# A change to a kernel

A Trainium2 kernel in raw Bass. Each change is traced through the code before it is run; then its result is given, and at the end why.

## The inputs

From the reference program:

~~~python
D_MODEL = 2048
BATCH = 1
SEQ = 256
DEPTH = 1
CHUNK = 64
D_CONV = 1024
CONV_WIDTH = 31
N_HEADS = 16
HEAD_DIM = 64
D_ATTN = N_HEADS * HEAD_DIM
IDX_HEADS = 16
IDX_DIM = 64
TOPK_MAX = 256
Q_BLOCK = 128
N_BRANCH = 2
D_FF = -(-8 * D_MODEL // (3 * 256)) * 256
EPS = 1e-6
SZ_GLU = 2 * D_CONV
SZ_IQ = IDX_HEADS * IDX_DIM
SZ_GATE = N_BRANCH * D_MODEL
OFF_1 = SZ_GLU
OFF_2 = OFF_1 + D_ATTN
OFF_3 = OFF_2 + D_ATTN
OFF_4 = OFF_3 + D_ATTN
OFF_5 = OFF_4 + SZ_IQ
OFF_6 = OFF_5 + IDX_DIM
OFF_7 = OFF_6 + IDX_HEADS
D_IN = OFF_7 + SZ_GATE
MIX_WIDTH = D_MODEL
ATTN_WIDTH = MIX_WIDTH // 2
CONV_WIDTH_2 = MIX_WIDTH - ATTN_WIDTH
N_HEADS_2 = 8
HEAD_DIM_2 = ATTN_WIDTH // N_HEADS_2
QK_DIM = HEAD_DIM_2 // 2
CONV_K = 3
D_FF_2 = ((8 * D_MODEL + 3 * 256 - 1) // (3 * 256)) * 256
N_BUCKETS = 32
MAX_DISTANCE = 128
NORM_EPS = 1e-6
SUBLN_EPS = 1e-5
IN_COLS = 3 * ATTN_WIDTH + 3 * CONV_WIDTH_2
_drawn_inputs = setup_inputs
def setup_inputs(seed=0):
    out = dict(first_inputs(seed))
    for name, value in second_inputs(seed + 1).items():
        if name != "x":
            out[name + "_2"] = value
    return out
def setup_inputs(seed=0):
    import zlib
    import numpy as np
    out = dict(_drawn_inputs(seed))
    spreads = {}
    factors = {'b_conv_ln': 5.285,
     'g_post_ffn': 2.715,
     'lambda_q2_2': 8.0,
     'lambda_k2_2': 8.0,
     'lambda_q1_2': 8.0,
     'lambda_k1_2': 8.0,
     'subln_gain_2': 2.93}
    for name, (base, spread) in spreads.items():
        noise = np.random.default_rng([zlib.crc32(name.encode()), seed]).standard_normal(out[name].shape)
        drawn = base * np.exp(spread * noise) if base else spread * noise
        out[name] = __import__('jax').numpy.asarray(drawn.astype(out[name].dtype))
    for name, factor in factors.items():
        out[name] = (out[name] * factor).astype(out[name].dtype)
    return out
~~~

## The kernel

This version passes the check below. Parts that the changes do not touch are left out, as marked.

~~~python
from collections import namedtuple
import numpy as np
import concourse.bass as bass
from concourse import mybir
T = 256
D = 2048
KW = 31
FCUT = [(0, 24), (24, 20)]
NRAW = 4
NSPL = 3
AHEAD = 2
ACTK = 24
# ... lines 13 to 33 left out
        self.kind, self.j, self.x, self.st = kind, j, x, st
        self.first, self.last, self.apart, self.by = first, last, apart, by
        self.p0 = self.p1 = None
        self.emptied = []
        self.before = None
class Plan:
    def __init__(self):
        self.units, self.pieces, self.chunks = [], [], []
        self.ada_at, self.mark = {}, {}
        self.later, self.owed, self.turn = [], 0.0, 0
        self.ada_no = {}
        self.count = {"ACT": 0, "DVE": 0}
        self.last_of = {}
    def ada(self, queue, n):
        for tag in [queue.pop(0) for _ in range(min(n, len(queue)))]:
            self.ada_no[tag] = len(self.ada_no) + 1
            self.ada_at.setdefault(len(self.pieces), []).append(len(self.units))
            self.units.append(Unit("ada", "w_ada", (tag[0] * 16 + tag[1]) * 128 * 2048, 4, 512, tag, self.ada_no[tag]))
    def chunk(self, kind, j, x, by, st=None, first=True, last=True, apart=False, evictions=2):
# ... lines 53 to 55 left out
        ch = Chunk(kind, j, x, st, first, last, apart, by)
        ch.before = self.last_of.get(st) if first else None
# ... lines 58 to 64 left out
    def mm(self, ch, src, off, kt, n, k0, share=0.0):
        for half in range(2):
            h = kt // 2
            ch.p1 = len(self.pieces)
            ch.p0 = ch.p1 if ch.p0 is None else ch.p0
            self.pieces.append(Piece(len(self.units), half, h, n, ch, range(k0 + half * h, k0 + half * h + h)))
        self.units.append(Unit("mm", src, off, kt, n, None, None))
        self.owed += share
        if self.owed >= 1:
            self.owed -= 1
            self.ada(self.later, 1)
    def three(self, chs, src, blocks):
        order = [(ch, half) for half in range(2) for ch in chs]
        for i, c in enumerate(blocks):
            for half in range(2):
# ... lines 80 to 82 left out
                self.pieces.append(Piece(len(self.units), half, 2, 512, ch, range(2 * h, 2 * h + 2)))
            self.units.append(Unit("mm", src, c * 4 * 128 * 2048, 4, 512, None, None))
            yield i
# ... lines 86 to 91 stand in the diff
    p = Plan()
    early = [(w, c) for c in range(16) for w in (1, 0)]
    p.later += [(2, c) for c in range(16)]
# ... lines 95 to 128 left out
    for j in range(4):
        p.cols(p.chunk("wo", j, "mix", "DVE", apart=j == 3), "w_o", j, range(4), 4, 0.9)
    assert not p.later
    p.later += [(5, c) for c in range(16)]
# ... lines 133 to 140 stand in the diff
        p.cols(p.chunk("v2", j, "g0", "ACT"), "w_in_2", 4 + j, range(4), 4)
    p.here("conv2")
    for j in range(2):
        p.cols(p.chunk("gatec2", j, "g0", "ACT"), "w_in_2", 8 + j, range(4), 4)
# ... lines 145 to 147 left out
    for c in (0, 2):
        two = []
# ... lines 150 to 156 left out
    p.here("end")
    return p
def plan_ffn(p, layer, ext):
# ... lines 160 to 165 stand in the diff
            p.cols(ch, "w_up" + ext, f0 // 4 + c, range(4), 4, 0.25)
        p.here(f"down{layer}{part}")
        for j in range(4):
# ... lines 169 to 177 left out
    def one(self, *step):
        self.n += 1
        assert self(*step)[1] == self.n, (step, self.n)
        return self.sem, 1
class Waits:
    def __init__(self, engine):
        self.engine, self.passed = engine, {}
    def wait_ge(self, sem, value):
        if self.passed.get(sem.name, 0) < value:
            self.passed[sem.name] = value
            self.engine.wait_ge(sem, value)
class Lane:
    def __init__(self):
        self.jobs, self.n = [], 0
    def begin(self, slot, job):
        self.n += 1
        self.jobs.append([slot, self.n, job])
    def slot(self, s):
        for job in sorted(j for j in self.jobs if j[0] <= s):
            try:
                while job[0] <= s:
                    job[0] = s + next(job[2])
            except StopIteration:
                self.jobs.remove(job)
def build(nc, A):
# ... lines 203 to 212 left out
    P = make_plan()
    M = P.mark
    NP = len(P.pieces)
    def sb(name, shape, dt=f32):
        return nc.alloc_sbuf_tensor(name, [128] + shape, dt)
    X = sb("X", [2, D])
# ... lines 219 to 221 left out
    HTh = sb("HTh", [16, T], f32r)
    HTl = sb("HTl", [16, T], f32r)
    GT = sb("GT", [D])
    ident = sb("ident", [128])
# ... lines 226 to 230 left out
    MA = sb("MA", [2, 16])
    MB = sb("MB", [2, 16])
# ... lines 233 to 268 left out
    stg = [at(f"stg{i}", 75776 + 2048 * i, [512]) for i in range(6)]
# ... lines 270 to 281 left out
    RR = SUMS[:, 56:60]
    GROW = at("GROW", 75776 + 2048 * 6, [128])
    assert P0 + 75776 + 2048 * 6 + 512 <= nc.sbuf_usable_end
    bank = [nc.alloc_psum_tensor(f"bank{i}", [128, 512], f32) for i in range(6)]
    both = nc.alloc_psum_tensor("bank67", [128, 2, 512], f32)
    bank += [both[:, 0, :], both[:, 1, :]]
    spare = [0]
    def cols(n):
        spare[0] += n
        assert spare[0] <= 256
        return STT[:, spare[0] - n:spare[0]]
# ... lines 293 to 295 left out
    rr_res = [cols(2) for _ in range(4)]
    rr_mod = cols(2)
    xx, xm_sum, mm_sum, lin = [cols(2) for _ in range(4)]
    xm, mm = cols(8), cols(8)
    junk = PR0[:, :, :].rearrange("p a b -> p (a b)")
    def vec(name, i=0, n=1):
        a, m = vl[name]
        return VECS[:, a + i:a + i + n]
    def r32(ap):
        return ap.bitcast(f32)
    def tri(ap, a):
        return ap.rearrange("p (a b) -> p a b", a=a)
    def cs(j):
        return slice(j * 512, j * 512 + 512)
    def tk(t):
        return slice(t * 128, t * 128 + 128)
    def pair(ap, c):
        return ap[:, c:c + 2, :].rearrange("p a b -> p (a b)")
    S = nc.alloc_semaphore
    raw_in = [S(f"raw{i}_in") for i in range(NRAW)]
    vec_in, lam_in, c_in, row_in, grow_out, rb_in, rd_out, scr_in, bt_in, out_done = [
        S(n) for n in ("vec_in", "lam_in", "c_in", "row_in", "grow_out", "rb_in", "rd_out", "scr_in", "bt_in", "out_done")]
    x_in = [S(f"x{i}_in") for i in range(2)]
    hi_done, lo_done, pe_done, pe_t0 = [S(n) for n in ("hi_done", "lo_done", "pe_done", "pe_t0")]
    emptied = {"ACT": S("act_emptied"), "DVE": S("dve_emptied")}
    ada_done = S("ada_done")
    def steps(name, items):
        return Steps(nc, name, items)
    R = range
# ... lines 325 to 327 left out
    ada_mod = steps("ada_mod", [(4, j) for j in R(4)])
    gr_dve = steps("gr_dve", list(R(2)))
    gr_pe = steps("gr_pe", list(R(2)))
    gr_act = steps("gr_act", list(R(2)))
# ... lines 332 to 356 left out
    ON_ACT = [j % 4 != 3 for j in R(KW)]
# ... lines 358 to 366 left out
    mt_dve = steps("mt_dve", [(j, t) for j in R(4) for t in R(2)])
    sq_act = [steps(f"sq{n}_act", [(j, t) for j in R(4) for t in R(2)]) for n in R(4)]
    late = [(3, 0), (3, 1)]
    times = [steps(f"times{n}_dve", [(j, t) for j in R(3) for t in R(2)] + late) for n in R(4)]
# ... lines 371 to 378 stand in the diff
                                             "mmean0", "msum1", "mmean1", "minv0", "minv1"]))
    res_dve.append(steps("res3_dve", ["sum0", "mean0", "inv0", (0, 0), (1, 0), "sum1", "mean1", (2, 0), "inv1", *TQ[3:]]))
    res_act = [
        steps("res0_act", ["root0", "mroot0", "root1", "mroot1"]),
        steps("res1_act", ["root0", "root1", *QT, "mroot0", "mroot1"]),
        steps("res2_act", ["root0", "root1", *QT, "mroot0", "mroot1"]),
        steps("res3_act", ["root0", "root1"])]
# ... lines 386 to 395 stand in the diff
    f_dve = [steps(f"f{n}_dve", f_items) for n in R(2)]
    TJ2 = [(n, j, t) for n in ("q", "k") for j in R(2) for t in R(2)]
    TJ2 += [("u", 0, 0), ("u", 0, 1), ("g", 0, 0), ("g", 0, 1), ("u", 1, 0), ("u", 1, 1), ("g", 1, 0), ("g", 1, 1)]
    t2_pe = steps("t2_pe", TJ2)
    t2_act = steps("t2_act", [x for x in TJ2 if x[0] != "g"])
    gated = steps("gated_dve", [x for x in TJ2 if x[0] == "g"])
# ... lines 402 to 404 left out
    dif_dve = [steps(f"dif{t}_dve", [(k, g) for g in R(4) for k in
                                     ("l0", "l1", "l2", "l3", "max", "rec", "lm0", "a0", "w0", "lm1", "a1", "w1")]
                     + ["mean", "inv", "norm", "ev0", "lo0", "ev1", "lo1"]) for t in R(2)]
    c2_dve = steps("c2_dve", ["pad", *[(j, c) for c0 in (0, 4) for j in R(3) for c in R(c0, c0 + 4)], "mean", "inv",
# ... lines 409 to 411 left out
    ends = {ch.p1: ch for ch in P.chunks if ch.last}
    aparts = [ch for ch in P.chunks if ch.apart]
    final = {"wo": 0, "out2c": 2}
    last_of = dict(zip((ch.p1 for ch in aparts), range(4)))
    def chunk_of(kind, j):
        return next(ch for ch in P.chunks if ch.kind == kind and ch.j == j and ch.last)
    def empty(kind, j, t):
        ch = chunk_of(kind, j)
# ... lines 420 to 424 left out
    def ada_of(which, c):
        return ada_done, P.ada_no[(which, c)]
    def flat(i):
        return raw[i % NRAW][:, :, :].rearrange("p a b -> p (a b)")
    def piece_aps(p):
        pc = P.pieces[p]
        n = pc.kt * pc.n
        return flat(pc.unit)[:, pc.half * n:pc.half * n + n], whi[p % NSPL][:, 0:n], wlo[p % NSPL][:, 0:n]
# ... lines 433 to 439 stand in the diff
            w.wait_ge(*att_act[0]("hi", k // 2))
            w.wait_ge(*att_act[1]("hi", k // 2))
        elif x == "ct":
# ... lines 443 to 448 stand in the diff
            w.wait_ge(*part_act[1](k))
        elif x == "f1":
            w.wait_ge(*part_act[2](k))
        elif x == "at2":
            w.wait_ge(*dif_act[0](f"hi{k // 4}"))
            w.wait_ge(*dif_act[1](f"hi{k // 4}"))
        elif x == "ct2":
# ... lines 456 to 462 stand in the diff
            w.wait_ge(*att_dve[0]("lo", k // 2))
            w.wait_ge(*att_dve[1]("lo", k // 2))
        elif x == "ct":
# ... lines 466 to 471 stand in the diff
            w.wait_ge(*g_dve[1](k))
        elif x == "f1":
            w.wait_ge(*g_dve[2](k))
        elif x == "at2":
            w.wait_ge(*dif_dve[0](f"lo{k // 4}"))
            w.wait_ge(*dif_dve[1](f"lo{k // 4}"))
        elif x == "ct2":
            w.wait_ge(*c2_dve("lo", k // 2 * 2))
# ... lines 480 to 497 left out
    SUM0 = 163
    def conv_slot(n):
# ... lines 500 to 505 stand in the diff
    def part_before(n, q):
        return 4 * (q - 2) + 3
# ... lines 508 to 550 left out
    def tensor(e):
        w = Waits(e)
        lane = Lane()
        def transposes(dst, src, n):
            for r in R(n):
# ... lines 556 to 561 stand in the diff
            xh, xl = XS[ch.x]
            w.wait_ge(hi_done, s + 1)
            if s == ch.p0 and ch.before:
                w.wait_ge(emptied[ch.before.by], ch.before.emptied[-1])
            if ch.kind == "kiwi":
                o = bank[2 * ch.st][0:80, 0:T]
                for ps in R(3):
                    if ps == 2:
# ... lines 570 to 578 stand in the diff
                return
            if ch.apart and s == ch.p1 - 1:
                half(s, 0)
                return
            if ch.apart and s == ch.p1:
                half(s, 0).then_inc(pe_t0, 1)
                half(s - 1, 1).then_inc(pe_done, 1)
                half(s, 1).then_inc(pe_done, 1)
# ... lines 587 to 602 stand in the diff
                             (lo if ps == 2 else hi)[:, j * 512:j * 512 + 512],
# ... lines 604 to 609 stand in the diff
            for j in R(4):
                e.matmul(bank[j][:, :], ones[0:1, :], CROW[0:1, cs(j)], start=True, stop=True).then_inc(*pro_pe.one(j))
        def xt(c):
            if c >= 4:
                w.wait_ge(*xt_act(c - 4))
            for j in R(4):
                cc, t = c + j // 2, j % 2
                w.wait_ge(x_in[t], 16)
                w.wait_ge(*pro_act(f"dg{t}"))
# ... lines 619 to 672 left out
        def attend(t):
            nk = 128 * (t + 1)
            bs = [bank[7]] if t == 0 else [bank[6], bank[5]]
# ... lines 676 to 724 left out
        def mix_t(j, t):
            b = bank[6 + t]
            w.wait_ge(*mix_dve("add", j, t))
            if j:
                w.wait_ge(*mt_dve(j - 1, t))
            else:
                w.wait_ge(*cv_dve("inv"))
# ... lines 732 to 785 stand in the diff
                w.wait_ge(*(gated(*TJ2[i - 1]) if TJ2[i - 1][0] == "g" else t2_act(*TJ2[i - 1])))
            else:
                w.wait_ge(*g_dve[1](11))
                w.wait_ge(*part_act[1](11))
# ... lines 790 to 869 left out
        lane.begin(SUM0, conv_sums())
        for j in R(4):
# ... lines 872 to 887 stand in the diff
        def copy(dst, src, scale=1.0):
            return e.activation(dst, src, ACT.Copy, scale=scale)
        def split(p):
            src, hi, lo = piece_aps(p)
            arrived(w, P.pieces[p].unit)
            if p >= NSPL:
                w.wait_ge(pe_done, p - NSPL + 1)
            copy(hi, src).then_inc(hi_done, 1)
        def square(junk, src, out):
            return e.activation(junk, src, ACT.Square, accum_out=out)
        def evict(ch, ts=R(2)):
            for t in ts:
# ... lines 900 to 946 left out
                elif ch.kind == "gate":
# ... lines 948 to 952 left out
                    e.activation(SG[:, t, :], B[:, :], ACT.Silu,
                                 scale=RR[:, 2 + t:3 + t] if n else 1.0).then_inc(emptied["ACT"], 1)
# ... lines 955 to 1136 left out
        def root(n, ap, after, name):
            w.wait_ge(*after)
            e.activation(ap, ap, ACT.Sqrt).then_inc(*res_act[n].one(name))
# ... lines 1140 to 1149 left out
        def row_squares(j, t):
            w.wait_ge(*rows_of(0, j, t))
            if (j, t) == (0, 0):
                w.wait_ge(*cv_dve("norm", 1))
            else:
                w.wait_ge(*mm_act(*JT[JT.index((j, t)) - 1]))
            e.activation(junk[:, 0:512], FO[:, t, cs(j)], ACT.Square, scale=D ** -0.5,
                         accum_out=mm[:, 4 * t + j:4 * t + j + 1]).then_inc(*mm_act.one(j, t))
# ... lines 1158 to 1168 left out
            xt_copy(14)
            yield 1
        def sqrt_table():
# ... lines 1172 to 1216 stand in the diff
            w.wait_ge(*f_turn[n](part, c, 15))
            if c == 0:
                w.wait_ge(pe_done, M[f"ffn{n}{part}"])
            copy(ACTh[:, 4 * c:4 * c + 4, :], FT[:, :, :]).then_inc(*f_act[n].one(part, c))
            yield 1
        def t2_job(i):
            name, j, t = TJ2[i]
            w.wait_ge(*t2_pe(name, j, t))
            dst, skip = {"q": (qT, 0), "k": (kT, 0), "u": (u2T, 2)}[name]
            copy(dst[:, 4 * j:4 * j + 4, skip + t * 128:skip + t * 128 + 128], tri(bank[4][:, :], 4)).then_inc(
                *t2_act.one(name, j, t))
            yield 1
# ... lines 1229 to 1290 left out
        e.activation(rr1, ss1, ACT.Sqrt, bias=eps1, scale=1.0 / D).then_inc(*pro_act.one("root"))
# ... lines 1292 to 1321 left out
        for n in R(2):
            lane.begin(GT_SLOT[n] + 1, gate_row(n))
        for j in R(3):
# ... lines 1325 to 1360 stand in the diff
        M_, A_, S_ = ALU.mult, ALU.add, ALU.subtract
        def stt(dst, a, s, b, op0, op1):
            return e.scalar_tensor_tensor(dst, a, s, b, op0, op1)
        def low(p):
            src, hi, lo = piece_aps(p)
            w.wait_ge(hi_done, p + 1)
            e.tensor_tensor(lo, src, r32(hi), S_).then_inc(lo_done, 1)
        def ada(i):
            which, c = P.units[i].tag
            layer = which // 3
            out = (MB, MA, GTC)[which % 3][:, layer, c:c + 1]
            src = flat(i)
            arrived(w, i)
            w.wait_ge(*pro_act("csil", 3))
            w.wait_ge(vec_in, 16)
            e.tensor_tensor_reduce(src, src, CB[:, :], 1.0, vec("bada", which * 16 + c), M_, A_, out).then_inc(ada_done, 1)
# ... lines 1377 to 1403 left out
                e.tensor_tensor(HTl[:, c, :], xT[:, c, :], r32(HTh[:, c, :]), S_).then_inc(*fh_dve.one("lo", c))
# ... lines 1405 to 1415 left out
                e.tensor_tensor(dst, src, GPB[:, cs(j)], M_).then_inc(emptied["DVE"], 1)
            else:
                e.tensor_tensor(src, src, GPB[:, cs(j)], M_).then_inc(*times[n].one(j, t))
        def late(n, t):
            if n in (0, 2):
                times_row(n, 3, t, bank[2 * chunk_of("wo" if n == 0 else "out2c", 3).st + t][:, :])
            else:
                times_row(n, 3, t, FO[:, t, cs(3)])
        def evict(ch, ts=R(2)):
# ... lines 1425 to 1431 left out
                    e.tensor_tensor(VV[:, t, 0:512] if (j, n) == (3, 6) else pt, B, pt, A_).then_inc(emptied["DVE"], 1)
# ... lines 1433 to 1461 left out
                    e.tensor_tensor(FO[:, t, cs(j)], B, FO[:, t, cs(j)], A_).then_inc(emptied["DVE"], 1)
# ... lines 1463 to 1581 left out
            e.tensor_scalar(stg[5][:, 0:T], bank[7][:, 0:T], 1.0 / 1024, EPS, M_, A_).then_inc(*cv_dve.one("mean"))
# ... lines 1583 to 1592 left out
                e.tensor_tensor(CTl[:, c, :], cv[:, c, :], r32(CTh[:, c, :]), S_).then_inc(*cv_dve.one("lo", c))
# ... lines 1594 to 1606 left out
        def add(n, q, t):
            src = (FO, FO, FO2, FO)[n]
            w.wait_ge(*res_dve[n](f"inv{t}"))
            w.wait_ge(*rows_of(n, q, t))
            if n == 0:
                w.wait_ge(x_in[t], 32)
            else:
                w.wait_ge(*res_dve[n - 1](q, t))
            stt(X[:, t, cs(q)], src[:, t, cs(q)], rr_res[n][:, t:t + 1], X[:, t, cs(q)], M_, A_).then_inc(
                *res_dve[n].one(q, t))
        def mean(n, out, k, t, after, name):
            w.wait_ge(*after)
            e.tensor_reduce(out, SUMS[:, 8 * k + 4 * t:8 * k + 4 * t + 4], AX.X, A_).then_inc(
                *res_dve[n].one(f"{name}sum{t}"))
            w.wait_ge(*res_dve[n](f"{name}sum{t}"))
            e.tensor_scalar(out, out, 1.0 / D, EPS, M_, A_).then_inc(*res_dve[n].one(f"{name}mean{t}"))
        def inverse(n, out, t, name):
            w.wait_ge(*res_act[n](f"{name}root{t}"))
            e.reciprocal(out, out).then_inc(*res_dve[n].one(f"{name}inv{t}"))
        def cross(j, t):
            w.wait_ge(*rows_of(0, j, t))
            w.wait_ge(x_in[t], 32)
            if (j, t) != (0, 0):
                w.wait_ge(*xm_dve(*JT[JT.index((j, t)) - 1]))
            e.tensor_tensor_reduce(junk[:, 512:1024], X[:, t, cs(j)], FO[:, t, cs(j)], 2.0 / D, 0.0, M_, A_,
                                   xm[:, 4 * t + j:4 * t + j + 1]).then_inc(*xm_dve.one(j, t))
        def cross_job(j):
            if j == 0:
                e.tensor_scalar(xx, ss1, 1.0 / D, EPS, M_, A_).then_inc(*xx_dve.one("mean"))
# ... lines 1636 to 1638 left out
        def square_mean(t):
            rd, c = res_dve[0], slice(t, t + 1)
            w.wait_ge(*xm_dve(3, t))
            e.tensor_reduce(xm_sum[:, c], xm[:, 4 * t:4 * t + 4], AX.X, A_).then_inc(*rd.one(f"xsum{t}"))
            w.wait_ge(*mm_act(3, t))
            e.tensor_reduce(mm_sum[:, c], mm[:, 4 * t:4 * t + 4], AX.X, A_).then_inc(*rd.one(f"msum{t}"))
            w.wait_ge(*rd(f"inv{t}"))
            w.wait_ge(*rd(f"msum{t}"))
            stt(lin[:, c], mm_sum[:, c], rr_res[0][:, c], xm_sum[:, c], M_, A_).then_inc(*rd.one(f"lin{t}"))
            w.wait_ge(*rd(f"lin{t}"))
            w.wait_ge(*xx_dve("mean"))
# ... lines 1650 to 1691 stand in the diff
                    w.wait_ge(*m_dve("full", c + 1))
                    e.tensor_tensor(pair(HTl, c), sg[:, :], r32(pair(HTh, c)), S_).then_inc(*m_dve.one("lo", c))
# ... lines 1694 to 1718 stand in the diff
                inverse(n, RR[:, 2 * n - 2 + t:2 * n - 1 + t], t, "m")
        def turned(n, part, c, ops):
            before = f_items.index((part, c)) - 1
            for t in R(2):
                w.wait_ge(*empty("up", (n, part, c), t))
            if before >= 0:
                w.wait_ge(*f_act[n](*f_items[before]))
                w.wait_ge(*f_dve[n](*f_items[before]))
# ... lines 1727 to 1775 left out
            e.tensor_scalar(sums, sums, 1.0 / 128, 1e-5, M_, A_).then_inc(*dd.one("mean"))
# ... lines 1777 to 1819 left out
        def conv2():
            w.wait_ge(*c2_pe("sum"))
            w.wait_ge(*t2_pe("u", 1, 1))
            e.tensor_scalar(stg[2][:, 0:T], bank[7][:, 0:T], 1.0 / 1024, EPS, M_, A_).then_inc(*c2_dve.one("mean"))
# ... lines 1824 to 1882 left out
        for j in R(2):
            lane.begin(M["conv2"] + 24 * j + 19, taps(4 * j))
            for t in R(2):
# ... lines 1886 to 1899 stand in the diff
                    if s == 2:
                        for _ in first_h(1):
                            pass
# ... lines 1903 to 1909 stand in the diff
    def gpsimd(e):
        w = Waits(e)
        e.memset(ident[:, :], 0.0).then_inc(*pro_pool.one("zero"))
        w.wait_ge(*pro_pool("zero"))
        e.affine_select(out=ident[:, :], in_=ident[:, :], compare_op=ALU.not_equal, fill=1.0, base=0,
                        pattern=[[-1, 128]], channel_multiplier=1).then_inc(*pro_pool.one("ident"))
# ... lines 1916 to 1938 left out
def arrays_of(inp):
    g = {k: np.asarray(v) for k, v in inp.items()}
    w_in = g["w_in"][0]
    vec = {
# ... lines 1943 to 1965 left out
    blocks = out["w_in"].reshape(-1, 128, 4, 512)
    a, b, c = [blocks[4 * i].copy() for i in FIRST[:3]]
    for i, two in zip(FIRST[:3], [(a[:, :2], b[:, :2]), (c[:, :2], a[:, 2:]), (b[:, 2:], c[:, 2:])]):
        blocks[4 * i] = np.concatenate(two, axis=1)
    out["w_kiwi"] = w_in[:, 6144:6224].reshape(16, 128, 80).transpose(1, 0, 2).reshape(-1)
    out["w_in_2"] = tiles(g["w_in_2"][0])
# ... lines 1972 to 1994 left out
~~~

## The check

Each version is built for the chip and then run in the instruction-level simulator with its race detector on. The run must end, and the outputs must be finite and agree with the reference within bounds. A version can fail by a data race, a semaphore race, a deadlock, NaN or inf, wrong values, a read of memory that it has not written, or a refusal by the build. The simulator fills memory that was never written with NaN and refuses most reads of bytes that still belong to an earlier tile.

## Change 1, to the kernel above

~~~diff
--- before.py
+++ after.py
@@ -86,6 +86,10 @@
     def cols(self, ch, src, c, kgs, nkg, share=0.0):
         for i, g in enumerate(kgs):
             self.mm(ch, src, (c * nkg + g) * 128 * 2048, 4, 512, 4 * i, share)
+    def two(self, chs, srcs, nkg):
+        for g in range(nkg):
+            for ch, (src, c) in zip(chs, srcs):
+                self.mm(ch, src, (c * nkg + g) * 128 * 2048, 4, 512, 4 * g)
     def here(self, name):
         self.mark[name] = len(self.pieces)
 def make_plan():
@@ -133,8 +137,7 @@
     plan_ffn(p, 0, "")
     assert not p.later
     p.here("in2")
-    for j in range(2):
-        p.cols(p.chunk("q2", j, "g0", "ACT"), "w_in_2", j, range(4), 4)
+    p.two([p.chunk("q2", j, "g0", "ACT") for j in range(2)], [("w_in_2", j) for j in range(2)], 4)
     for j in range(2):
         p.cols(p.chunk("k2", j, "g0", "ACT"), "w_in_2", 2 + j, range(4), 4)
     for j in range(2):
@@ -160,6 +163,11 @@
     for part, (f0, fn) in enumerate(FCUT):
         p.here(f"ffn{layer}{part}")
         for c in range(fn // 4):
+            if part == 0 and c == 0:
+                chs = [p.chunk("gate", (layer, 0, 0), f"f{layer}", "ACT"), p.chunk("up", (layer, 0, 0), f"f{layer}", "DVE")]
+                p.two(chs, [("w_gate" + ext, 0), ("w_up" + ext, 0)], 4)
+                p.owed += 1.0
+                continue
             ch = p.chunk("gate", (layer, part, c), f"f{layer}", "ACT")
             p.cols(ch, "w_gate" + ext, f0 // 4 + c, range(4), 4)
             ch = p.chunk("up", (layer, part, c), f"f{layer}", "DVE")
@@ -371,8 +379,8 @@
     QT = [(q, t) for q in R(4) for t in R(2)]
     TQ = [(q, t) for t in R(2) for q in R(4)]
     JT = QT
-    res_dve = [steps("res0_dve", ["sum0", "mean0", "inv0", "xsum0", "msum0", "lin0", "quad0", (0, 0), "minv0", "dg0",
-                                  "sum1", "mean1", "inv1", "xsum1", "msum1", "lin1", "quad1", (0, 1), "minv1", "dg1",
+    res_dve = [steps("res0_dve", ["sum0", "mean0", "inv0", "xsum0", "msum0", "lin0", "quad0", (0, 0), "minv0", "xs0",
+                                  "sum1", "mean1", "inv1", "xsum1", "msum1", "lin1", "quad1", (0, 1), "minv1", "xs1",
                                   *QT[2:]])]
     for n in (1, 2):
         res_dve.append(steps(f"res{n}_dve", ["sum0", "mean0", "inv0", (0, 0), "sum1", "mean1", "inv1", *QT[1:], "msum0",
@@ -386,10 +394,15 @@
     xx_dve = steps("xx_dve", ["mean"])
     xm_dve = steps("xm_dve", [(j, t) for j in R(4) for t in R(2)])
     mm_act = steps("mm_act", [(j, t) for j in R(4) for t in R(2)])
-    part_pe = [steps(f"part{n}_pe", list(R(0, 16, 2))) for n in R(3)]
-    part_act = [steps(f"part{n}_act", list(R(16))) for n in R(3)]
-    m_dve = steps("m_dve", [s for c in R(0, 16, 2) for s in (("full", c), ("full", c + 1), ("lo", c))])
-    g_dve = [None] + [steps(f"g{n}_dve", list(R(16))) for n in (1, 2)]
+    q0_pe = [steps(f"q0{n}_pe", list(R(2))) for n in R(3)]
+    q0_act = [steps(f"q0{n}_act", [(c, t) for t in R(2) for c in R(4)]) for n in R(3)]
+    q0_dve = [steps("q00_dve", [("hi", 0, 0), ("hi", 2, 0), ("lo", 0), ("hi", 0, 1), ("hi", 2, 1), ("lo", 1)])]
+    q0_dve += [steps(f"q0{n}_dve", [("lo", c, t) for t in R(2) for c in R(4)]) for n in (1, 2)]
+    xs_act = steps("xs_act", [(q, t) for q in R(1, 4) for t in R(2)])
+    part_pe = [steps(f"part{n}_pe", list(R(4, 16, 2))) for n in R(3)]
+    part_act = [steps(f"part{n}_act", list(R(4, 16))) for n in R(3)]
+    m_dve = steps("m_dve", [s for c in R(4, 16, 2) for s in (("full", c), ("full", c + 1), ("lo", c))])
+    g_dve = [None] + [steps(f"g{n}_dve", list(R(4, 16))) for n in (1, 2)]
     f_items = [(p, c) for p in R(2) for c in R(FCUT[p][1] // 4)]
     f_turn = [steps(f"f{n}_turn", [(p, c, i) for p, c in f_items for i in R(16)]) for n in R(2)]
     f_act = [steps(f"f{n}_act", f_items) for n in R(2)]
@@ -433,7 +446,7 @@
     XS = {"h": (HTh, HTl), "g0": (HTh, HTl), "f0": (HTh, HTl), "f1": (HTh, HTl), "mix": (HTh, HTl), "at": (ATh, ATl),
           "at2": (ATh, ATl), "ct": (CTh, CTl), "ct2": (CTh, CTl), "a00": (ACTh, ACTl), "a01": (ACTh, ACTl),
           "a10": (ACTh, ACTl), "a11": (ACTh, ACTl)}
-    def wait_hi(w, x, k):
+    def wait_hi(w, x, k, t):
         if x == "h":
             w.wait_ge(*fh_act(k))
         elif x == "at":
@@ -443,6 +456,10 @@
             w.wait_ge(*cv_act("hi", k))
         elif x == "mix":
             w.wait_ge(*mt_act(k // 4, 1))
+        elif x == "f0" and k < 4:
+            w.wait_ge(*q0_dve[0]("hi", k // 2 * 2, t))
+        elif x in ("g0", "f1") and k < 4:
+            w.wait_ge(*q0_act[1 if x == "g0" else 2](k, t))
         elif x == "f0":
             w.wait_ge(*part_act[0](k))
         elif x == "g0":
@@ -456,7 +473,7 @@
             w.wait_ge(*c2_act("hi", k // 2 * 2))
         else:
             w.wait_ge(*f_act[int(x[1])](int(x[2]), k // 4))
-    def wait_lo(w, x, k):
+    def wait_lo(w, x, k, t):
         if x == "h":
             w.wait_ge(*fh_dve("lo", k))
         elif x == "at":
@@ -466,6 +483,10 @@
             w.wait_ge(*cv_dve("lo", k))
         elif x == "mix":
             w.wait_ge(*mt_dve(k // 4, 1))
+        elif x == "f0" and k < 4:
+            w.wait_ge(*q0_dve[0]("lo", t))
+        elif x in ("g0", "f1") and k < 4:
+            w.wait_ge(*q0_dve[1 if x == "g0" else 2]("lo", k, t))
         elif x == "f0":
             w.wait_ge(*m_dve("lo", k // 2 * 2))
         elif x == "g0":
@@ -500,6 +521,7 @@
         return CONV0 + 4 * n // 3
     GT_SLOT = [M["conv"] + 6, M["down01"] - 2]
     B0, B1, B2, B3 = M["ffn00"], M["in2"], M["ffn10"], M["end"]
+    starts = {B0: 0, B1: 1, B2: 2}
     DIF0 = M["conv2"] - 12
     def part_banks(q):
         return bank[4 + 2 * (q % 2)], bank[5 + 2 * (q % 2)]
@@ -556,6 +578,11 @@
                 i = e.transpose(dst[:, r * 128:r * 128 + 128], src[:, r * 128:r * 128 + 128], ident[:, :])
             return i
         def piece(s):
+            if s in starts:
+                begin(starts[s])
+                return
+            if s - 1 in starts:
+                return
             pc = P.pieces[s]
             ch = pc.chunk
             hi, lo = whi[s % NSPL], wlo[s % NSPL]
@@ -570,9 +597,9 @@
                         w.wait_ge(lo_done, s + 1)
                     for j, k in enumerate(pc.ks):
                         if ps == 0:
-                            wait_hi(w, ch.x, k)
+                            wait_hi(w, ch.x, k, 1)
                         elif ps == 1:
-                            wait_lo(w, ch.x, k)
+                            wait_lo(w, ch.x, k, 1)
                         i = e.matmul(o, (lo if ps == 2 else hi)[:, j * 80:j * 80 + 80], (xl if ps == 1 else xh)[:, k, :],
                                      start=ps == 0 and k == 0, stop=ps == 2 and k == 15)
                 i.then_inc(pe_done, 1)
@@ -587,16 +614,21 @@
                 return
             half(s, 0, 1).then_inc(pe_done, 1)
         def half(s, *ts):
+            for ps in R(3):
+                i = one_pass(s, ps, *ts)
+            return i
+        def one_pass(s, ps, *ts):
             pc = P.pieces[s]
             ch = pc.chunk
             hi, lo = whi[s % NSPL], wlo[s % NSPL]
             xh, xl = XS[ch.x]
-            for ps, j, t in [(ps, j, t) for ps in R(3) for j in R(pc.kt) for t in ts]:
+            w.wait_ge(hi_done, s + 1)
+            for j, t in [(j, t) for j in R(pc.kt) for t in ts]:
                 k = pc.ks[j]
                 if ps == 0:
-                    wait_hi(w, ch.x, k)
+                    wait_hi(w, ch.x, k, t)
                 elif ps == 1:
-                    wait_lo(w, ch.x, k)
+                    wait_lo(w, ch.x, k, t)
                 else:
                     w.wait_ge(lo_done, s + 1)
                 i = e.matmul(bank[2 * ch.st + t][:, :], (xl if ps == 1 else xh)[:, k, tk(t)],
@@ -604,6 +636,45 @@
                              start=ch.first and ps == 0 and s == ch.p0 and j == 0,
                              stop=ch.last and ps == 2 and s == ch.p1 and j == pc.kt - 1)
             return i
+        def first_quarter(n, t):
+            if t == 0:
+                if n == 0:
+                    w.wait_ge(*gr_act(0))
+                    w.wait_ge(*mt_dve(3, 1))
+                elif n == 1:
+                    w.wait_ge(*gr_act(1))
+                else:
+                    w.wait_ge(*c2_dve("inv"))
+                    w.wait_ge(*gated("g", 1, 1))
+                    for u in R(2):
+                        w.wait_ge(*dif_dve[u]("ev1"))
+            w.wait_ge(*(res_dve[n](0, t) if n else res_dve[0](f"xs{t}")))
+            src = X[:, t, cs(0)] if n else stg[4 + t]
+            transposes(bank[4 + t], src, 4).then_inc(*q0_pe[n].one(t))
+        def begin(n):
+            a = (B0, B1, B2)[n]
+            b = a + 1
+            ch = P.pieces[a].chunk
+            first_quarter(n, 0)
+            w.wait_ge(emptied[ch.before.by], ch.before.emptied[-1])
+            one_pass(a, 0, 0)
+            one_pass(a, 2, 0)
+            if n:
+                one_pass(a, 1, 0)
+            one_pass(b, 0, 0)
+            first_quarter(n, 1)
+            if n == 0:
+                one_pass(a, 1, 0)
+            else:
+                one_pass(b, 1, 0)
+            one_pass(a, 0, 1)
+            one_pass(a, 2, 1)
+            one_pass(b, 0, 1)
+            if n == 0:
+                one_pass(b, 1, 0)
+            one_pass(b, 2, 0, 1)
+            one_pass(a, 1, 1).then_inc(pe_done, 1)
+            one_pass(b, 1, 1).then_inc(pe_done, 1)
         def c_row():
             w.wait_ge(*pro_dve("ones"))
             w.wait_ge(c_in, 16)
@@ -732,54 +803,29 @@
                 w.wait_ge(*att_dve[1]("lo", 3))
             transposes(b, MIX[:, t, cs(j)], 4).then_inc(*mt_pe.one(j, t))
             yield 1
-        def modulated(q):
+        def quarter(n, q):
             bs = part_banks(q)
-            if q == 0:
-                w.wait_ge(*gr_act(0))
-                w.wait_ge(*mt_dve(3, 1))
-            elif q >= 2:
-                w.wait_ge(*part_act[0](4 * (q - 2) + 3))
-                w.wait_ge(*m_dve("lo", 4 * (q - 2) + 2))
-            else:
-                w.wait_ge(*mt_dve(3, 1))
+            if q == 2:
+                w.wait_ge(*q0_act[n](3, 1))
+                if n:
+                    w.wait_ge(*q0_dve[n]("lo", 3, 1))
+            elif q == 3:
+                w.wait_ge(*part_act[n](7))
+                w.wait_ge(*(g_dve[n](7) if n else m_dve("lo", 6)))
             for t in R(2):
-                w.wait_ge(*res_dve[0](f"dg{t}"))
-                w.wait_ge(*res_dve[0](q, t))
+                w.wait_ge(*(res_dve[n](q, t) if n else xs_act(q, t)))
                 for i, c in enumerate(R(4 * q, 4 * q + 4, 2)):
                     for j in R(2):
                         o = 256 * j + 128 * t
-                        m = e.matmul(bs[i][:, o:o + 128], X[:, t, (c + j) * 128:(c + j) * 128 + 128], stg[5][:, tk(t)],
-                                     start=True, stop=True)
-                    if t:
-                        m.then_inc(*part_pe[0].one(c))
-        def gained(n, q):
-            bs = part_banks(q)
-            if q >= 2:
-                w.wait_ge(*part_act[n](4 * (q - 2) + 3))
-                w.wait_ge(*g_dve[n](4 * (q - 2) + 3))
-            elif n == 1:
-                w.wait_ge(*gr_act(1))
-            else:
-                w.wait_ge(*c2_dve("inv"))
-                w.wait_ge(*gated("g", 1, 1))
-                for t in R(2):
-                    w.wait_ge(*dif_dve[t]("ev1"))
-            for t in R(2):
-                w.wait_ge(*res_dve[n](q, t))
-                for i, c in enumerate(R(4 * q, 4 * q + 4, 2)):
-                    for j in R(2):
-                        o = 256 * j + 128 * t
-                        m = e.transpose(bs[i][:, o:o + 128], X[:, t, (c + j) * 128:(c + j) * 128 + 128], ident[:, :])
+                        k = (c + j) * 128
+                        src = X[:, t, k:k + 128] if n else stg[4 + t][:, k - 512 * q:k - 512 * q + 128]
+                        m = e.transpose(bs[i][:, o:o + 128], src, ident[:, :])
                     if t:
                         m.then_inc(*part_pe[n].one(c))
         def norm_parts(n):
-            for q in R(4):
-                if n == 0:
-                    modulated(q)
-                    yield 2 if q else 1
-                else:
-                    gained(n, q)
-                    yield 1
+            for q in R(1, 4):
+                quarter(n, q)
+                yield (3, 4, 1)[q - 1]
         def t2_job(i):
             name, j, t = TJ2[i]
             if i:
@@ -872,16 +918,18 @@
             for t in R(2):
                 lane.begin(M["conv"] + 4 * j + 6 + t, mix_t(j, t))
         for n, b in enumerate((B0, B1, B2)):
-            lane.begin(b, norm_parts(n))
+            lane.begin(b + 3, norm_parts(n))
         for i, (name, j, t) in enumerate(TJ2):
-            lane.begin(T2_SLOT[name] + (24 if name in "ug" else 8) * j + 1 + t, t2_job(i))
+            lane.begin(t2_slot(name, j, t), t2_job(i))
         for t in R(2):
             lane.begin(DIF0 + 7 * (t == 0), differ(t))
         lane.begin(M["out2"] + 5, conv2_sum())
         for s in R(NP):
             lane.slot(s)
             piece(s)
-    T2_SLOT = {"q": B1 + 8, "k": B1 + 24, "u": M["conv2"] + 16, "g": M["conv2"] + 24}
+    T2_SLOT = {"q": B1 + 14, "k": B1 + 24, "u": M["conv2"] + 16, "g": M["conv2"] + 24}
+    def t2_slot(name, j, t):
+        return T2_SLOT[name] + {"q": 2, "k": 8, "u": 24, "g": 24}[name] * j + 1 + t
     def scalar(e):
         w = Waits(e)
         lane = Lane()
@@ -1172,45 +1220,90 @@
             w.wait_ge(*pro_dve("ones"))
             e.activation(LC[:, 7:8], ones[:, 0:1], ACT.Sqrt)
             yield 1
-        def residual(n, t):
-            evict(aparts[n], (t,))
-            if n == 0 and t:
+        def full(t, *blocks):
+            for c in blocks:
+                w.wait_ge(*ada_mod(4, 3))
+                w.wait_ge(*ada_of(3, 15))
+                w.wait_ge(*sq_act[0](1, t))
+                w.wait_ge(*q0_pe[0](t))
+                e.activation(stg[2 + t][:, c * 128:c * 128 + 128], bank[4 + t][:, c * 128:c * 128 + 128], ACT.Identity,
+                             bias=MB[:, 1, c:c + 1], scale=MA[:, 1, c:c + 1]).then_inc(*q0_act[0].one(c, t))
+        def gain_hi(n, t, *blocks):
+            for c in blocks:
+                w.wait_ge(*q0_pe[n](t))
+                w.wait_ge(pe_done, B1 if n == 1 else M["out2"])
+                e.activation(HTh[:, c, tk(t)], bank[4 + t][:, c * 128:c * 128 + 128], ACT.Identity,
+                             scale=vec("g3" if n == 1 else "g4", c)).then_inc(*q0_act[n].one(c, t))
+        def res_root(n, t):
+            root(n, rr_res[n][:, t:t + 1], res_dve[n](f"mean{t}"), f"root{t}")
+        def boundary(n, s):
+            evict(aparts[n], (0,))
+            res_root(n, 0)
+            if n == 0:
+                row_squares(3, 0)
+            split(s + AHEAD)
+            if n == 0:
+                evict(aparts[0], (1,))
                 root(0, rr_mod[:, 0:1], res_dve[0]("quad0"), "mroot0")
-            root(n, rr_res[n][:, t:t + 1], res_dve[n](f"mean{t}"), f"root{t}")
-            if n == 0:
-                row_squares(3, t)
-                if t:
-                    root(0, rr_mod[:, 1:2], res_dve[0]("quad1"), "mroot1")
+                res_root(0, 1)
+                full(0, 0, 1)
+                row_squares(3, 1)
+                full(0, 2, 3)
+                root(0, rr_mod[:, 1:2], res_dve[0]("quad1"), "mroot1")
+                full(1, 0, 1, 2, 3)
+                return
+            if n == 1:
+                gain_hi(1, 0, 0, 1)
+                evict(aparts[1], (1,))
+            else:
+                evict(aparts[2], (1,))
+                gain_hi(2, 0, 0, 1)
+            gain_hi(n, 0, 2)
+            res_root(n, 1)
+            gain_hi(n, 0, 3)
+            gain_hi(n, 1, 0, 1, 2, 3)
+        def scaled(q):
+            for t in R(2):
+                w.wait_ge(*res_dve[0](q, t))
+                w.wait_ge(*res_dve[0](f"xs{t}"))
+                if q > 1:
+                    w.wait_ge(*part_pe[0](4 * q - 2))
+                else:
+                    w.wait_ge(*q0_pe[0](t))
+                e.activation(stg[4 + t][:, :], X[:, t, cs(q)], ACT.Identity, scale=rr_mod[:, t:t + 1]).then_inc(
+                    *xs_act.one(q, t))
         def modulated(q):
             bs = part_banks(q)
             for i, c in enumerate(R(4 * q, 4 * q + 4, 2)):
                 w.wait_ge(*part_pe[0](c))
                 for j in R(2):
-                    w.wait_ge(pe_done, M["ffn00"])
+                    w.wait_ge(pe_done, B0)
                     e.activation(HTh[:, c + j, :], bs[i][:, j * T:j * T + T], ACT.Identity, bias=MB[:, 1, c + j:c + j + 1],
                                  scale=MA[:, 1, c + j:c + j + 1]).then_inc(*part_act[0].one(c + j))
+        def residual(n, t):
+            evict(aparts[n], (t,))
+            res_root(n, t)
         def norm_modulated():
-            w.wait_ge(*ada_mod(4, 3))
-            w.wait_ge(*ada_of(3, 15))
-            for q in R(4):
+            for q in R(1, 4):
+                scaled(q)
+                yield 1
                 modulated(q)
-                yield 2 if q else 1
+                yield (2, 3, 1)[q - 1]
         def norm_gained(n):
             gain = "g3" if n == 1 else "g4"
             for q in R(4):
                 bs = part_banks(q)
-                for i, c in enumerate(R(4 * q, 4 * q + 4, 2)):
+                for i, c in enumerate(R(4 * q, 4 * q + 4, 2) if q else ()):
                     w.wait_ge(*part_pe[n](c))
-                    w.wait_ge(pe_done, (B0, B1, B2)[n] if n == 1 else M["out2"])
+                    w.wait_ge(pe_done, B1 if n == 1 else M["out2"])
                     for j in R(2):
                         e.activation(HTh[:, c + j, :], bs[i][:, j * T:j * T + T], ACT.Identity,
                                      scale=vec(gain, c + j)).then_inc(*part_act[n].one(c + j))
-                yield 1
-            for q in R(4):
+                if q:
+                    yield 1
                 for t in R(2):
                     res_square(n, q, t)
-                if q % 2:
-                    yield 1
+                yield (2, 2, 3, 1)[q]
             for t in R(2):
                 root(n, RR[:, 2 * n - 2 + t:2 * n - 1 + t], res_dve[n](f"mmean{t}"), f"mroot{t}")
         def turned(n, part, c):
@@ -1325,36 +1418,35 @@
             lane.begin(M["wo"] + 8 * j + 13, rows_job(j))
         for b in (B0, B1, B2, B3):
             lane.begin(b - 6, sqrt_table())
-        lane.begin(B0, norm_modulated())
-        lane.begin(B1, norm_gained(1))
-        lane.begin(B2, norm_gained(2))
+        lane.begin(B0 + 2, norm_modulated())
+        lane.begin(B1 + 1, norm_gained(1))
+        lane.begin(B2 + 1, norm_gained(2))
         for n in R(2):
             for part, c in f_items:
                 at_slot, ops = turn_slot(n, part, c)
                 lane.begin(at_slot + 16 // ops, turned(n, part, c))
         for i, (name, j, t) in enumerate(TJ2):
             if name != "g":
-                lane.begin(T2_SLOT[name] + (24 if name == "u" else 8) * j + 1 + t, t2_job(i))
+                lane.begin(t2_slot(name, j, t), t2_job(i))
         for t in R(2):
             lane.begin(DIF0 + 7 * (t == 0), differ(t))
         lane.begin(M["out2"] + 3, conv2_act())
         lane.begin(M["out2"] + 8, row_load("norm_mix_post_2", res_dve[1](3, 1), dif_pe[0]("OT1"), dif_pe[1]("OT1")))
         lane.begin(M["down10"], row_load("norm_ffn_post_2", res_dve[2](3, 1)))
         for s in R(NP + 1):
-            if s in last_of:
-                for t in R(2):
-                    residual(last_of[s], t)
-            if s - 1 in last_of:
-                lane.slot(s)
             if s == 2:
                 for _ in first_h(1):
                     pass
-            if s + AHEAD < NP:
+            if s + 1 in starts:
+                boundary(starts[s + 1], s)
+            elif s in last_of:
+                for t in R(2):
+                    residual(last_of[s], t)
+            elif s + AHEAD < NP:
                 split(s + AHEAD)
             if s - 1 in ends and s - 1 not in last_of:
                 evict(ends[s - 1])
-            if s - 1 not in last_of:
-                lane.slot(s)
+            lane.slot(s)
     def vector(e):
         w = Waits(e)
         lane = Lane()
@@ -1650,42 +1742,102 @@
             stt(rr_mod[:, c], lin[:, c], rr_res[0][:, c], xx[:, c], M_, A_).then_inc(*rd.one(f"quad{t}"))
         def residual(n, t):
             rr = rr_res[n][:, t:t + 1]
-            if n % 2:
-                evict(aparts[n], (t,))
-            if (n, t) == (3, 1):
+            evict(aparts[n], (t,))
+            if t:
                 add(3, 1, 0)
             mean(n, rr, n, t, sq_act[n](3, t), "")
-            if t == 0 or n == 0:
+            if t == 0:
                 late(n, t)
-            if (n, t) == (3, 1):
+            else:
                 add(3, 2, 0)
-            if n == 0:
-                cross(3, t)
             inverse(n, rr, t, "")
-            if n == 0:
-                square_mean(t)
-            if (n, t) == (3, 1):
+            if t:
                 late(3, 1)
                 add(3, 3, 0)
             add(n, 0, t)
-            if n == 0:
-                diagonal(t)
-        def diagonal(t):
+        def scaled(t):
             inverse(0, rr_mod[:, t:t + 1], t, "m")
             w.wait_ge(*res_dve[0](f"minv{t}"))
+            w.wait_ge(*res_dve[0](0, t))
+            w.wait_ge(*sq_act[0](2, t))
             w.wait_ge(*cv_act("hi", 7))
-            e.tensor_scalar(stg[5][:, tk(t)], ident[:, :], rr_mod[:, t:t + 1], None, M_).then_inc(
-                *res_dve[0].one(f"dg{t}"))
+            e.tensor_scalar(stg[4 + t][:, :], X[:, t, cs(0)], rr_mod[:, t:t + 1], None, M_).then_inc(
+                *res_dve[0].one(f"xs{t}"))
+        def high(t, *blocks):
+            src = tri(stg[2 + t][:, :], 4)
+            for c in blocks:
+                w.wait_ge(*q0_act[0](c + 1, t))
+                w.wait_ge(pe_done, B0)
+                e.tensor_copy(HTh[:, c:c + 2, tk(t)], src[:, c:c + 2, :]).then_inc(*q0_dve[0].one("hi", c, t))
+        def rest(n, t, *blocks):
+            if n == 0:
+                w.wait_ge(*q0_dve[0]("hi", 2, t))
+                e.tensor_tensor(HTl[:, 0:4, tk(t)], tri(stg[2 + t][:, :], 4), r32(HTh[:, 0:4, tk(t)]), S_).then_inc(
+                    *q0_dve[0].one("lo", t))
+            for c in blocks:
+                w.wait_ge(*q0_act[n](c, t))
+                stt(HTl[:, c, tk(t)], bank[4 + t][:, c * 128:c * 128 + 128], vec("g3" if n == 1 else "g4", c),
+                    r32(HTh[:, c, tk(t)]), M_, S_).then_inc(*q0_dve[n].one("lo", c, t))
+        def boundary(n, s):
+            rr = rr_res[n]
+            if n == 1:
+                evict(aparts[1], (0,))
+            mean(n, rr[:, 0:1], n, 0, sq_act[n](3, 0), "")
+            late(n, 0)
+            if n == 0:
+                cross(3, 0)
+            inverse(n, rr[:, 0:1], 0, "")
+            if n == 0:
+                square_mean(0)
+            add(n, 0, 0)
+            if n == 0:
+                scaled(0)
+            if n == 1:
+                evict(aparts[1], (1,))
+                rest(1, 0, 0, 1)
+            mean(n, rr[:, 1:2], n, 1, sq_act[n](3, 1), "")
+            if n == 0:
+                late(0, 1)
+                cross(3, 1)
+                high(0, 0)
+            if n == 2:
+                rest(2, 0, 0, 1)
+            inverse(n, rr[:, 1:2], 1, "")
+            if n == 0:
+                square_mean(1)
+                high(0, 2)
+            add(n, 0, 1)
+            if n == 0:
+                scaled(1)
+                rest(0, 0)
+                high(1, 0, 2)
+            else:
+                rest(n, 0, 2, 3)
+            pieces_ahead(s)
+            if n == 0:
+                rest(0, 1)
+            else:
+                rest(n, 1, 0, 1, 2, 3)
+        def pieces_ahead(s):
+            if s >= 0:
+                for i in P.ada_at.get(s + AHEAD, ()):
+                    ada(i)
+            low(s + AHEAD)
         def norm_modulated():
-            for q in R(4):
+            for t in R(2):
+                add(0, 1, t)
+            yield 3
+            for q in R(1, 4):
                 bs = part_banks(q)
                 for i, c in enumerate(R(4 * q, 4 * q + 4, 2)):
                     sg = stg[c // 2 % 4]
                     w.wait_ge(*part_act[0](c + 1))
-                    if c >= 8:
+                    if c >= 12:
                         w.wait_ge(*m_dve("lo", c - 8))
+                    elif c >= 8:
+                        w.wait_ge(*sq_act[0](3, 1))
                     else:
-                        w.wait_ge(*sq_act[0](3, 1))
+                        w.wait_ge(*q0_dve[0]("lo", c // 2 % 2))
                     for j in R(2):
                         e.tensor_scalar(sg[:, j * T:j * T + T], bs[i][:, j * T:j * T + T], MA[:, 1, c + j:c + j + 1],
                                         MB[:, 1, c + j:c + j + 1], M_, A_).then_inc(*m_dve.one("full", c + j))
@@ -1694,25 +1846,27 @@
                 if q < 3:
                     for t in R(2):
                         add(0, q + 1, t)
-                yield 2 if q else 1
+                yield (3, 4, 1)[q - 1]
         def norm_gained(n):
             gain = "g3" if n == 1 else "g4"
+            if n == 2:
+                late(2, 1)
             for t in R(2):
                 add(n, 1, t)
-            for q in R(4):
-                if 1 <= q < 3:
-                    for t in R(2):
-                        if q + 1 == 3 and t == 1:
-                            late(n, 1)
-                        add(n, q + 1, t)
+            yield 3
+            for q in R(1, 4):
                 bs = part_banks(q)
                 for i, c in enumerate(R(4 * q, 4 * q + 4, 2)):
                     w.wait_ge(*part_act[n](c + 1))
                     for j in R(2):
                         stt(HTl[:, c + j, :], bs[i][:, j * T:j * T + T], vec(gain, c + j), r32(HTh[:, c + j, :]), M_,
                             S_).then_inc(*g_dve[n].one(c + j))
-                yield 1
-            yield 2
+                if q < 3:
+                    if n == 1 and q == 2:
+                        late(1, 1)
+                    for t in R(2):
+                        add(n, q + 1, t)
+                yield (3, 4, 2)[q - 1]
             for t in R(2):
                 mean(n, RR[:, 2 * n - 2 + t:2 * n - 1 + t], 4 + n, t, res_act[n](3, t), "m")
             for t in R(2):
@@ -1886,14 +2040,14 @@
                 lane.begin(T2_SLOT["g"] + 24 * j + 1 + t, gate_t(j, t))
         lane.begin(M["out2"] + 5, conv2())
         for s in R(-AHEAD, NP + 1):
-            if s in last_of:
+            if s - 1 in ends and ends[s - 1].kind == "part":
+                evict(ends[s - 1])
+            if s + 1 in starts:
+                boundary(starts[s + 1], s)
+            elif s in last_of:
                 for t in R(2):
                     residual(last_of[s], t)
-            if s - 1 in last_of:
-                lane.slot(s)
-            if s - 1 in ends and ends[s - 1].kind == "part":
-                evict(ends[s - 1])
-            if s + AHEAD < NP:
+            elif s + AHEAD < NP:
                 if s >= 0:
                     for i in P.ada_at.get(s + AHEAD, ()):
                         ada(i)
@@ -1903,7 +2057,7 @@
                 low(s + AHEAD)
             if s - 1 in ends and s - 1 not in last_of and ends[s - 1].kind != "part":
                 evict(ends[s - 1])
-            if s >= 0 and s - 1 not in last_of:
+            if s >= 0:
                 lane.slot(s)
         for q in R(1, 4):
             add(3, q, 1)
~~~

### Trace

1. Hunks in order.
- `two()` interleaves two chunks by k-group. It is used for `q2` and the first `gate`/`up` pair, with `p.owed += 1.0`.
- `res_dve[0]`: `dg` becomes `xs`. New steps are `q0_pe`, `q0_act`, `q0_dve` and `xs_act`; `part_*`, `m_dve` and `g_dve` start at 4.
- `wait_hi`/`wait_lo` take `t`; k<4 waits on `q0_*`.
- PE: `begin(n)` replaces slots B and B+1. `first_quarter` transposes into `bank[4+t]`, `quarter` handles q=1..3, and lanes and `t2_slot` move.
- ACT: `full`, `gain_hi`, `boundary`, `scaled`; these touch `stg[2..5]`, `HTh` and banks 4 and 5.
- DVE: `boundary`, `scaled`, `high`, `rest`, `pieces_ahead`, plus new yields and loop order.

2. Step order (`assert self(*step)[1] == self.n`).
- `res_dve[0]` in `boundary(0)` gives sum0, mean0, inv0, xsum0, msum0, lin0, quad0, (0,0), minv0, xs0, then the same for t=1. This matches the list.
- For n=1,2 it gives sum0, mean0, inv0, (0,0), sum1, mean1, inv1, (0,1), then QT. This matches.
- `res_act[0]` gives root0, mroot0, root1, mroot1. `q0_act` runs t=0 c0..3, then t=1.
- `q0_dve[0]` gives hi00, hi20, lo0, hi01, hi21, lo1. All match.
- `late(n, 0)` comes in `boundary` for n=0,1,2. `late(n, 1)` comes in `boundary` for n=0, before `add(1,3,·)` for n=1, and at lane start for n=2.

3. Piece to k map under `two`. Pieces B..B+3 cover k0..3 (gate, gate, up, up), B+4..7 cover k4..7, B+8..11 cover k8..11, and B+12..15 cover k12..15.
- PE: `quarter(1)` at B+3, q2 at B+6, q3 at B+10, each ahead of its first use.
- In `begin`, the first matmul into each bank is `one_pass(a,0,t)` with `start` set. Passes 0, 1 and 2 are issued once for each (piece, t).
- The last uses of piece a precede `one_pass(a,1,1).then_inc(pe_done)`. The Trainium skill's "TensorE: Matmul & The Clock Gate" states that matmuls finish in program order, so that increment covers them.

4. Does `begin(0)` deadlock? At slot s=B−1, ACT runs `split(B+1)`, which needs `pe_done ≥ B−1`. The apart chunk gives that without outside help.
- PE `one_pass(a,0,0)` needs hi(0,0), and `one_pass(b,0,0)` needs hi(2,0).
- DVE `high(0,2)` follows `square_mean(1)`, which needs `row_squares(3,1)`. ACT issues that after `full(0,0,1)`, which needs only `q0_pe(0)`.
- `one_pass(a,1,0)` needs lo(0), from `rest(0,0)` after `scaled(1)`. That needs mroot1, which needs quad1, and quad1 is already issued.
- `one_pass(a,2,0)` needs `low(B)`, issued at slot B−2.
- `one_pass(b,2,…)` needs `low(B+1)`. It follows `high(1,0,2)`, which needs `q0_pe(1)`, issued earlier on PE.
- No cycle forms. For n=1,2, `first_quarter(n,1)` needs `add(n,0,1)`, which needs root1. ACT issues root1 after `gain_hi(n,0,2)`, which depends only on `q0_pe(0)`.

5. Lane slots after the boundary.
- n=0, ACT: `scaled(1)` at B+2, `modulated(1)` at B+3, `scaled(2)` at B+5, mod2 at B+6, `scaled(3)` at B+9, mod3 at B+10.
- n=0, DVE (begin line not printed; slot B taken): adds at B, q1 with add(2) at B+3, q2 with add(3) at B+6, q3 at B+10.
- Each producer sits at the same slot or an earlier one. At ACT slot B+3, `split(B+5)` needs `pe_done ≥ B+3` (piece B+2), which PE issues before `quarter(1)`. Slots B+6 and B+10 follow the same arithmetic.
- n≥1, ACT: squares q0 at B+1, q1 at B+3, q2 at B+6 (1+2), q3 at B+10 (1+3), roots at B+12. DVE: q3 at B+10, means at B+12. These are aligned.
- The gate chunk's eviction at slot B+14 reads `RR` after the inverses at B+12.

6. PSUM banks 4 and 5.
- `part_banks`: q1 uses 6,7; q2 uses 4,5; q3 uses 6,7.
- ACT and DVE both read `bank[4+t]` for n≥1. `rest(n,t,c)` waits only on `q0_act[n](c,t)`. So DVE may read columns 0..127 of bank 4 while ACT runs `gain_hi(n,0,2)` on columns 256..383 of the same bank.
- The Trainium skill's "PSUM — Partial Sum Buffer" states that two engines on one bank and quadrant collide, including read against read at disjoint columns.
- Test for n=1. ACT issues `gain_hi(1,0,0,1)`, `evict`, `gain_hi(1,0,2)`. DVE issues `evict(aparts[1],(1,))`, then `rest(1,0,0,1)` with `w.wait_ge(*q0_act[n](c, t))` for c=0,1, counts 1 and 2. ACT's read for c=2 carries count 3.
- ACT's `evict(aparts[1],(1,))` squares the chunk after DVE's evict. It has no printed wait on `q0_dve`, and `gain_hi` waits only on `q0_pe` and `pe_done`.
- For t=1 the case is plain. `gain_hi(n,1,0,1,2,3)` runs four reads of `bank[5]`. `rest(n,1,0,…)` starts after count 5 while counts 6 to 8 are outstanding.
- The replaced code waited on `part_act[n](c+1)`, which covered every ACT read of `bs[i]` before DVE touched that bank. The new code has no such whole-bank wait, so the two engines are unordered on banks 4 and 5.

7. Can timing close step 6? Before `rest(n,1,…)` DVE waits on res steps, `q0_act` up to count 4 through `rest(n,0,2,3)`, and `hi_done ≥ B+1`, which ACT raised before those. None of these implies counts 6 to 8. For n=0 the first-quarter blocks of these banks are read by ACT alone, since `rest(0,t)` reads `stg[2+t]`. The overlap therefore arises at B1 and B2 only. These are reads of disjoint bytes, so the result is a bank conflict and not a byte hazard.

8. Write-after-read on the banks.
- `quarter(n,2)` waits on `q0_act(3,1)` and `q0_dve("lo",3,1)`, the final counts, which closes banks 4 and 5.
- `quarter(n,3)` waits on `part_act(7)` and `g_dve(7)` or `m_dve("lo",6)`.
- `quarter(n,1)` relies on the waits in `first_quarter(n,0)`, made earlier on PE.
- The q2 `t2_job` at B1+15 writes bank 4 and, for i=0, waits on `g_dve[1](11)` and `part_act[1](11)`, the readers of q=2. It reads q2 j=0, evicted at slot B1+14; j=1 is evicted at B1+16 and read at B1+17.

9. `stg` for n=0.
- `stg[4+t]`: DVE `scaled` writes, then PE reads after `xs{t}`. ACT `scaled(1)` waits on `q0_pe(t)`.
- For q=2 the wait is `part_pe[0](6)`, the last transpose of quarter 1; for q=3 it is count 10. Both are covered.
- `stg[2+t]`: c=4 uses `stg[2]` and waits on lo(0); c=6 uses `stg[3]` and waits on lo(1); c=12 and 14 wait on `m_dve("lo",4)` and `("lo",6)`.
- Which `stg` the squares use as junk is decided in lines left out, so `sq_act[0](1,t)` and `(2,t)` cannot be checked.

10. `HTh`/`HTl` and operands.
- `high` waits on `pe_done ≥ B0`, after the last `wo` read of `HTh`, and `rest(0,t)` follows through hi(2,t). `gain_hi` waits on B1 or `M["out2"]`.
- `stt` in `rest` has one PSUM tensor input, which is legal. `tensor_copy` writes f32r in SBUF, a 4-byte element; the Trainium skill does not say more on that.
- No allocation grows. Seven semaphores are added; the total cannot be formed from the printed lines.
- `p.owed += 1.0` equals the 4×0.25 removed, so the number of `ada` releases holds. Each may shift later; the lines that `assert not p.later` depends on are partly left out.

11. Weighing. Step order, deadlock and the write hazards on the banks close on printed lines. The open finding is steps 6 and 7: ACT and DVE read banks 4 and 5 at B1 and B2 with only per-block waits. The missing order holds on every schedule, while an actual overlap in time is only possible. It is met first at B1, and it counts as a failure if the detector treats cross-engine reads of one bank as a conflict. If it does not, the riskiest access left is DVE `scaled` writing `stg[4+t]`, guarded by `sq_act[0](2,t)` and `cv_act("hi",7)`. The forecast is a PSUM bank conflict reported as a race.

Verdict before the run: it fails with a data race (chance of passing: 36 in 100).

### Result

The version failed with a data race.

~~~text
PsumBankConflict: PSUM bank conflict (core 0): DVE READ(bank4) and the earlier Activation READ(bank4) both use PSUM bank 4, partitions 0-31, and nothing orders them: the earlier instruction is Activation instruction #980 and engine DVE is only synchronized with Activation instructions through #977.
Prior Instruction I-3589 : ACT Activation out=[dt.float32r@HTh_set+512:[[4096, 128], [1, 128]]] in=[dt.float32@bank4_set+256:[[512, 128], [1, 128]], 0, dt.float32@VECS_set+34:[[497, 128], [1, 1]], 0] func=ActivationFunctionType.Identity  update:S[q01_act]++1
Current Instruction I-7405 : DVE TensorScalarPtr wait:S[q01_act]>=1 out=[dt.float32r@HTl_set:[[4096, 128], [1, 128]]] in=[dt.float32@bank4_set:[[512, 128], [1, 128]], dt.float32@VECS_set+32:[[497, 128], [1, 1]], dt.float32@HTh_set:[[4096, 128], [1, 128]]] op0=AluOpType.mult reverse0=False op1=AluOpType.subtract reverse1=False apply_transpose=False is_tensor_scalar_addr=False is_scalar_tensor_tensor=True is_tensor_tensor_scan=False negate_second_output=False  update:S[q01_dve]++1
~~~

## Trying a fix

Steps 6 and 7 found this. DVE I-7405 is `rest(1, 0, 0, 1)` at c=0, bank4 column 0, ordered by `q01_act` >= 1; ACT I-3589 is `gain_hi(1, 0, 2)`, bank4+256. `rest` needs count (3, t), and ACT must issue c=3 before `res_root`, otherwise both engines wait.

~~~diff
--- before.py
+++ after.py
@@ -1259,7 +1259,6 @@
                 evict(aparts[2], (1,))
                 gain_hi(2, 0, 0, 1)
-            gain_hi(n, 0, 2)
+            gain_hi(n, 0, 2, 3)
             res_root(n, 1)
-            gain_hi(n, 0, 3)
             gain_hi(n, 1, 0, 1, 2, 3)
         def scaled(q):
@@ -1776,5 +1775,5 @@
                     *q0_dve[0].one("lo", t))
             for c in blocks:
-                w.wait_ge(*q0_act[n](c, t))
+                w.wait_ge(*q0_act[n](3, t))
                 stt(HTl[:, c, tk(t)], bank[4 + t][:, c * 128:c * 128 + 128], vec("g3" if n == 1 else "g4", c),
                     r32(HTh[:, c, tk(t)]), M_, S_).then_inc(*q0_dve[n].one("lo", c, t))
~~~

Every DVE read of bank 4 or 5 in `rest` now follows all four ACT reads, at B1 and B2 alike. The four t=0 reads need only `q0_pe(0)` and an already reached `pe_done`, so `mean` for t=1 still runs before `res_root` needs it; the t=1 reads need `add(n, 0, 1)`, issued earlier. No step count changes. The remaining risk is a second fault in left-out lines or at B2, hidden so far. Chance of passing: 77 in 100.

The patched version passed the check.

The patched version passed, so the conflict reported at B1 is gone; it was not run on a chip. The patch cures the fault: one wait covers all four ACT reads of the row's bank, for banks 4 and 5 at B1 and B2. The reorder around `res_root` is needed only at B1, where DVE runs `rest(1, 0, 0, 1)` before `mean` for t=1. At B2 `mean` for t=1 comes before `rest(2, 0, 0, 1)`, so the old order would not have deadlocked there. No run tested the reorder alone. The patch gives up the per-block overlap of ACT and DVE, and `root1` before block 3. The change's other parts stay.

## Why change 1 failed

The deciding rule is in the Trainium skill's "PSUM — Partial Sum Buffer": two engines on one bank and quadrant collide, read against read and at disjoint columns included. Before the change, `part_act[n](c + 1)` covered both ACT reads of `bs[i]` before DVE touched that bank.

A chip would be harmed whenever the reads overlap in time, with a collision error and wrong data by that page (not run).

The trace in hindsight. Step 6 decided it, with the reported pair of reads. Its bank 5 case and the B2 cases are the same fault (not reached in the first run); the patched version closes them. The result settles step 11's doubt: the detector counts read against read.

False steps:
- Step 4, "depends only on `q0_pe(0)`" and "needs only `q0_pe(0)`": `full` also waits on `ada_mod`, `ada_of` and `sq_act`; `gain_hi` also waits on `pe_done`.
- Step 7, "`hi_done ≥ B+1`": `low(B+1)` waits for B+2.
- Step 9, "count 10": step 10 of `part_pe[0]` is count 4.
- Step 8, `quarter(n,2)` waits on `q0_dve("lo",3,1)`: it does so only under `if n:`; at n=0 it waits on `q0_act` alone, and DVE reads no first-quarter bank there.
- Step 10, "Seven semaphores": 3+3+3+1 = 10 new `steps`.

Step 5's DVE start slot and step 6's account of `evict` rested on left-out lines.

To carry over. When a change lets two of TensorE, ScalarE and VectorE access one PSUM bank and quadrant, check that a wait or a chain of waits, in either direction, orders every such pair of accesses, reads at disjoint columns included. A wait for one block is enough only if the other engine's remaining accesses lie in another bank or quadrant, or are ordered with this one by other waits.
